# Gated linear recurrence layer, then banded attention layer, with norms and residuals

A Trainium2 kernel in raw Bass, and a series of changes to it. Each change is traced through the code, then its result is given.

The kernel runs two layers over 1024 tokens of width 1024. The first is a gated linear recurrence computed head by head, and the second is attention over bands of keys with sinks; each ends in an output projection, an RMS norm and a residual sum in `mixed`. For projections the tensor engine multiplies operands that are split into a high and a low part, accumulating them in `proj_ps` (PSUM banks 0 to 3); it puts all other products in `mix_ps` (banks 4 to 7). The scalar engine makes high parts, exponentials and copies out of PSUM, the vector engine makes low parts, normalisations and sums, the sync queue loads weights, and the gpsimd queue moves residuals and result tiles. Every engine runs its own program, and only counted semaphores order one against another.

## The inputs

The reference program's inputs, by name, type and shape:

~~~text
x: float32 [1, 1024, 1024]
norm_pre: float32 [2, 1024]
norm_post: float32 [2, 1024]
a_w_in: float32 [1, 1024, 4096]
a_lb_logits: float32 [1, 1024]
a_norm: float32 [1, 1024]
a_w_out: float32 [1, 1024, 1024]
b_w_in: float32 [1, 1024, 2304]
b_sinks: float32 [1, 16]
b_w_out: float32 [1, 1024, 1024]
~~~

## The kernel

This version passes the check below. Parts that the changes do not touch are left out, as marked.

~~~python
from collections import namedtuple
import numpy as np
import concourse.bass as bass
from concourse import mybir
F32 = mybir.dt.float32
F32R = mybir.dt.float32r
I32 = mybir.dt.int32
ALU = mybir.AluOpType
ACT = mybir.ActivationFunctionType
AX_X = mybir.AxisListType.X
P = 128
D = 1024
T = 1024
KB = D // P
X_SLOTS = 4
TB = T // P
HALF = 512
EPS = 1e-6
CHUNK = 64
NCH = T // CHUNK
NPAIR = NCH // 2
SUB = 16
HEADS = D // P
A_BLOCKS = 4
A_COLUMN = (D, 0, 3 * D, 2 * D)
DH = 64
KV = 2
NJ = 4
B_KV_BLOCKS = 2
GATE_COLUMN = D + 2 * KV * DH
MASKED = -1.0e30
FIRST_A = 0
FIRST_B = FIRST_A + A_BLOCKS * HEADS
EARLY = (HEADS - 1, 2 * (NJ - 1))
BLK_B = A_BLOCKS * HEADS
BLK_END = BLK_B + B_KV_BLOCKS + 4 * NJ
def build(nc, x, norm_pre, norm_post, a_w_in, a_lb_logits, a_norm, a_w_out, b_w_in, b_sinks,
# ... lines 38 to 46 left out
    KIB = 1024
# ... lines 48 to 72 left out
    def zoned(zone):
        off = [zone]
        def take(name, shape, dt=F32):
            t = sb(name, shape, dt, offset=off[0])
            off[0] += int(np.prod(shape[1:])) * 4
            return t
        return take
# ... lines 80 to 121 left out
    woB_hi, woB_lo = z("woB_hi", [P, KB, D], F32R), z("woB_lo", [P, KB, D], F32R)
    woB_raw = sb("woB_raw", [P, KB, D], offset=zone2 + 32 * KIB)
    z = zoned(zone2 + 64 * KIB)
    gain_post = z("gain_post", [P, D])
    gain_pre = z("gain_pre", [P, D])
    y_norm = z("y_norm", [P, 2, D])
    z = zoned(zone2 + 64 * KIB)
    bias = z("bias", [P, NJ, 4 * P])
    gain_last = z("gain_last", [P, D])
    ps = nc.alloc_psum_tensor("ps", [P, 8, HALF], F32)
    proj_ps = [ps[:, 0:2, :], ps[:, 2:4, :]]
    mix_ps = [ps[:, 4:6, :], ps[:, 6:8, :]]
    def flat(ap):
        return ap.rearrange("p a b -> p (a b)")
    names = """
        ident_loaded const_loaded gain_in_loaded gains_loaded bias_loaded gain_last_loaded k_both_loaded resid_stored out_stored
        x_in_loaded0 x_in_loaded1 x_in_loaded2 x_in_loaded3 x_in_loaded4 x_in_loaded5 x_in_loaded6
        x_in_loaded7 raw_loaded0 raw_loaded1 resid_loaded0 resid_loaded1
        ones_set zeros_set keep_ones keep_set cols_set
        bound_shifted bound_exped bound_inverse bound_prob bound_ready bound_logged
        in_squared in_logged in_rms_ready in_scaled in_turned in_hi_ready in_lo_ready
        hi_ready lo_ready block_done last_half out_w_hi out_w_even_lo out_w_odd_lo
        out_w_loaded0 out_w_loaded1 out_w_loaded2 out_w_loaded3 out_w_loaded4 out_w_loaded5 out_w_loaded6 out_w_loaded7
        f_abs f_exp f_log f_neg_ready f_neg_exp f_neg_log log_f_ready log_nf_ready k_gate_ready
        log_f_full b_ready silu_q_ready gate_ready val_ready val_turned val_tok_ready
        k_dec_turned k_dec_tok_ready d3_ready e3q_ready e3k_ready q3_ready k3_ready d21_ready e21_ready
        k2_ready k1_ready dq1_ready eq1_ready q1_ready eb_ready dkd_ready ekd_ready decay_ready
        pair_decay_ready q_dec_b_ready q_dec_ready k_dec_a_ready k_dec_ready
        level3_done level2_done level1_done level0_done level3_kept level2_kept level1_kept level0_kept
        update_done state_step o_done o_squared square_hi_ready square_lo_ready mean_done mean_logged rstd_ready o_scaled mixed_ready
        early_hi_ready early_lo_ready mix_hi_ready mix_lo_ready out_tile_done y_squared y_logged y_rms y_scaled x1_ready
# ... lines 153 to 158 left out
    S = namedtuple("Semaphores", names)(*(nc.alloc_semaphore(n) for n in names))
# ... lines 160 to 165 left out
    def low_part(layer, m):
        return (S.out_w_odd_lo if m % 2 else S.out_w_even_lo), 4 * layer + m // 2 + 1
    def out_part(w, m):
        half, k = m // 4, m % 4 * 2
        return w[:, k:k + 2, half * HALF:(half + 1) * HALF]
    def first(value):
        return isinstance(value, int) and value == 0
    def row_tile(dram, t):
        return dram[0, ds(t * P, P), :].rearrange("p (k n) -> p k n", k=KB)
    def mixed_tile(t):
        return mixed[:, :, ds(t * P, P)]
    def gain_row(gains, layer):
        return gains[layer, :].partition_broadcast(P)
    def chunks(buf):
        return buf[:].rearrange("p (n c) -> p n c", c=CHUNK)
    def by_chunk(banks):
        return flat(banks).rearrange("p (n c) -> p n c", c=CHUNK)
    def halves(buf):
        return buf[:].rearrange("p (r e c) -> p r e c", e=2, c=CHUNK)
    def subs(buf):
        return buf[:].rearrange("p (n c) -> p n c", c=SUB)
    mix_flat = [flat(m) for m in mix_ps]
    with nc.Block() as block:
        @block.sync
        def _(sp):
            a_cols = a_w_in[0].rearrange("(k p) n -> p k n", p=P)
            b_cols = b_w_in[0].rearrange("(k p) n -> p k n", p=P)
            def load(slot, source, n):
                if not (isinstance(n, int) and n < 2):
                    sp.wait_ge(raw_loaded[slot], 16)
                    sp.wait_ge(S.lo_ready, n - 1)
                sp.dma_start(w_raw[:, slot], source).then_inc(raw_loaded[slot], 16)
            def a_head(h, first_block=0):
                for j in range(first_block, A_BLOCKS):
                    column = h * P + A_COLUMN[j]
                    if not first(h):
                        column = sp.snap(column)
                    load(j % 2, a_cols[:, :, ds(column, P)], h * A_BLOCKS + (FIRST_A + j))
            def out_weights(layer, w, w_raw_place):
                for m in range(KB):
                    half, k = m // 4, m % 4 * 2
                    if m == 0:
                        sp.wait_ge(S.last_half, (HEADS, HEADS + NJ)[layer])
                    elif half and k == 0:
                        sp.wait_ge(S.block_done, (BLK_B, BLK_END)[layer])
                    sp.dma_start(out_part(w_raw_place, m),
                                 w[0, k * P:(k + 2) * P, half * HALF:(half + 1) * HALF]
                                 .rearrange("(a p) n -> p a n", p=P)).then_inc(out_w_loaded[m], 16)
            def load_x(t):
                sp.dma_start(x_in[:, t], x[0, t * P:(t + 1) * P, :]).then_inc(x_in_loaded[t], 16)
            load_x(0)
            sp.dma_start(gain_in[:], gain_row(norm_pre, 0)).then_inc(S.gain_in_loaded, 16)
            load_x(1)
            load(0, a_cols[:, :, ds(A_COLUMN[0], P)], FIRST_A)
            load_x(2)
            load(1, a_cols[:, :, ds(A_COLUMN[1], P)], FIRST_A + 1)
            load_x(3)
            a_head(0, 2)
            with sp.Fori(1, HEADS) as h:
                a_head(h)
            out_weights(0, a_w_out, woA_raw)
            load(0, b_cols[:, :, D:D + P], FIRST_B)
            load(1, b_cols[:, :, D + P:D + 2 * P], FIRST_B + 1)
            with sp.Fori(1, NJ + 1) as i:
                for j in range(4):
                    column = i * 2 * P + ((GATE_COLUMN if j < 2 else 0) + (j % 2) * P - 2 * P)
                    load(j % 2, b_cols[:, :, ds(column, P)], i * 4 + (FIRST_B - 2 + j))
            out_weights(1, b_w_out, woB_raw)
        @block.gpsimd
        def _(pool):
            pool.dma_start(ident[:], identity).then_inc(S.ident_loaded, 16)
            pool.dma_start(masks[:], score_masks).then_inc(S.const_loaded, 16)
            with nc.allow_non_contiguous_dma("columns of 1024 numbers"):
                pool.dma_start(lb_tmp[:], a_lb_logits[0].rearrange("(h p) -> p h", p=P))\
                    .then_inc(S.const_loaded, 16)
                pool.dma_start(gn_col[:], a_norm[0].rearrange("(h p) -> p h", p=P))\
                    .then_inc(S.const_loaded, 16)
                for blk in range(2):
                    pool.dma_start(sink[blk * DH:(blk + 1) * DH],
                                   b_sinks[0].rearrange("(j b e) -> b j e", j=NJ, b=2)[blk]
                                   .partition_broadcast(DH)).then_inc(S.const_loaded, 16)
            for t in range(X_SLOTS, TB):
                pool.wait_ge(S.in_scaled, t - X_SLOTS + 1)
                pool.dma_start(x_in[:, t % X_SLOTS], x[0, t * P:(t + 1) * P, :]).then_inc(x_in_loaded[t], 16)
# ... lines 250 to 258 left out
            pool.wait_ge(S.mixed_ready, HEADS)
            pool.dma_start(gain_post[:], gain_row(norm_post, 0)).then_inc(S.gains_loaded, 16)
            pool.dma_start(gain_pre[:], gain_row(norm_pre, 1)).then_inc(S.gains_loaded, 16)
            def load_resid(source, layer, t, slot):
                pool.wait_ge(S.mix_lo_ready, t + (TB * layer + 1))
                if not (isinstance(t, int) and t + layer < 2):
                    pool.wait_ge(resid_loaded[slot], (t - slot) * 8 + 64 * layer)
                pool.dma_start(mixed_tile(t), row_tile(source, t)).then_inc(resid_loaded[slot], 16)
            def store(target, layer, t, stored):
                pool.wait_ge(S.x1_ready, t + (TB * layer + 1))
                pool.dma_start(row_tile(target, t), mixed_tile(t)).then_inc(stored, 16)
            for slot in range(2):
                load_resid(x, 0, slot, slot)
# ... lines 272 to 275 left out
            for t in range(TB - 2, TB):
                store(x1_store, 0, t, S.resid_stored)
            pool.wait_ge(S.out_tile_done, TB)
            pool.memset(q_even[:], 0.0).then_inc(S.zeroB_set, 1)
            pool.memset(q_odd[:], 0.0).then_inc(S.zeroB_set, 1)
            pool.memset(k_band[:, 0, :], 0.0).then_inc(S.zeroB_set, 1)
            pool.memset(v_swap[:, 0, :], 0.0).then_inc(S.zeroB_set, 1)
            pool.wait_ge(S.h_turned, TB)
            pool.dma_start(bias[:], alibi).then_inc(S.bias_loaded, 16)
            pool.dma_start(gain_last[:], gain_row(norm_post, 1)).then_inc(S.gain_last_loaded, 16)
            pool.wait_ge(S.k_raw_ready, 1)
            for g in range(KV):
                for half in range(2):
                    pool.dma_start(k_both[half * DH:(half + 1) * DH, g, :], k_raw[g * DH:(g + 1) * DH, :])\
                        .then_inc(S.k_both_loaded, 16)
            pool.wait_ge(S.k_both_loaded, 16 * 4)
            pool.wait_ge(S.v_tok_ready, 1)
            pool.wait_ge(S.zeroB_set, 4)
# ... lines 294 to 306 left out
                if g:
                    pool.wait_ge(S.pv_done, g * 8)
                cols = slice(g * DH, (g + 1) * DH)
                pool.tensor_copy(v_band[:, 1:NCH:2, :], v_tok[:, :, cols])
                pool.tensor_copy(v_band[:, 0:NCH:2, :], v_swap[:, :, cols]).then_inc(S.v_band_ready, 2)
            for g in range(KV):
                bands(g)
            low_weights(1, woB_raw, woB_hi, woB_lo)
            pool.wait_ge(S.resid_stored, 16 * TB)
            for slot in range(2):
                load_resid(x1_store, 1, slot, slot)
            with pool.Fori(1, TB // 2) as i:
                for slot in range(2):
                    load_resid(x1_store, 1, i * 2 + slot, slot)
                    store(out, 1, i * 2 + (slot - 2), S.out_stored)
            for t in range(TB - 2, TB):
                store(out, 1, t, S.out_stored)
            pool.wait_ge(S.out_stored, 16 * TB)
        @block.tensor
        def _(pe):
            def turn(src, dst):
                for k in range(KB):
                    last = pe.transpose(dst[:, k * P:(k + 1) * P], src[:, k * P:(k + 1) * P], ident[:])
                return last
            def three_pass(dst, w_hi, w_lo, v_hi, v_lo, start, stop):
                pe.matmul(dst, w_hi, v_hi, start=start, stop=False)
                pe.matmul(dst, w_lo, v_hi, start=False, stop=False)
                return pe.matmul(dst, w_hi, v_lo, start=False, stop=stop)
            def project(slot, half, h_hi, h_lo, rows=range(KB)):
                toks = slice(half * HALF, (half + 1) * HALF)
                for k in rows:
                    last = three_pass(proj_ps[slot][:, half, :], split_hi[:, slot, k, :], split_lo[:, slot, k, :],
                                      h_hi[:, k, toks], h_lo[:, k, toks], k == 0, k == KB - 1)
                return last
            pe.wait_ge(S.ident_loaded, 16)
            def turn_in(t):
                pe.wait_ge(S.in_scaled, t + 1)
                turn(x_scaled[:, t % 2], mix_flat[t % 2]).then_inc(S.in_turned, 1)
# ... lines 345 to 355 left out
            for j in range(2):
                project(j, 1, hA_hi, hA_lo).then_inc(S.block_done, 1)
            pe.wait_ge(S.ones_set, 1)
            pe.wait_ge(S.zeros_set, 4)
            def turn_values(p):
                pe.wait_ge(S.val_ready, p + 1)
                turn(val, mix_flat[0]).then_inc(S.val_turned, 1)
            def turn_keys(p):
                pe.wait_ge(S.k_dec_ready, p + 1)
                turn(k_dec, mix_flat[1]).then_inc(S.k_dec_turned, 1)
# ... lines 366 to 370 left out
            def level3(p):
                pe.wait_ge(S.q3_ready, p + 1)
                pe.wait_ge(S.k3_ready, p + 1)
                pe.wait_ge(S.val_tok_ready, p + 1)
                level(k3, q3, mix_flat[0], S.level3_done)
            def updates(p):
                pe.wait_ge(S.val_tok_ready, p + 1)
                pe.wait_ge(S.k_dec_tok_ready, p + 1)
                for r in range(NPAIR - 1):
                    cols = slice(r * P, (r + 1) * P)
                    last = pe.matmul(mix_flat[1][:, cols], k_dec[:, cols], val[:, cols], start=True, stop=True)
                last.then_inc(S.update_done, 1)
            def level2(p):
                pe.wait_ge(S.k2_ready, p + 1)
                pe.wait_ge(S.level3_kept, p + 1)
                level(k2, q3, mix_flat[0], S.level2_done)
            def level1(p):
                pe.wait_ge(S.k1_ready, p + 1)
                pe.wait_ge(S.q1_ready, p + 1)
                pe.wait_ge(S.state_step, p * (NPAIR - 1) + (NPAIR - 1))
                level(k1, q1, mix_flat[1], S.level1_done)
            def level0(p):
                pe.wait_ge(S.k_dec_a_ready, p + 1)
                pe.wait_ge(S.q_dec_b_ready, p + 1)
                pe.wait_ge(S.level2_kept, p + 1)
                for r in range(NPAIR):
                    last = pe.matmul(mix_ps[0][0:CHUNK, 0, r * CHUNK:(r + 1) * CHUNK], k_dec_a[:, r, :],
                                     q_dec_b[:, r, :], start=True, stop=True)
                last.then_inc(S.level0_done, 1)
            def outputs(p):
                pe.wait_ge(S.level1_kept, p + 1)
                pe.wait_ge(S.level0_kept, p + 1)
                pe.wait_ge(S.q_dec_ready, p + 1)
                for r in range(NPAIR):
                    cols = slice(r * P, (r + 1) * P)
                    last = pe.matmul(mix_flat[1][:, cols], val[:, cols], scores[:, r, :], start=True, stop=r == 0)
                    if r:
                        last = pe.matmul(mix_flat[1][:, cols], state[:, r - 1, :], q_dec[:, cols],
                                         start=False, stop=True)
                last.then_inc(S.o_done, 1)
            def means(p):
                pe.wait_ge(S.square_lo_ready, p + 1)
                for half in range(2):
                    toks = slice(half * HALF, (half + 1) * HALF)
                    pe.matmul(mix_ps[0][:, half, :], ones[:], square_hi[:, toks], start=True, stop=False)
                    last = pe.matmul(mix_ps[0][:, half, :], ones[:], square_lo[:, toks], start=False, stop=True)
                last.then_inc(S.mean_done, 1)
            def head_projections(h, between, first_block=0):
                free = ((S.gate_ready, 0), (S.val_ready, 0), (S.log_nf_ready, 1), (S.silu_q_ready, 1))
                for j in range(first_block, A_BLOCKS):
# ... lines 421 to 426 left out
                    for half in range(2):
                        last = project(j % 2, half, hA_hi, hA_lo)
                        if half == 1:
                            last.then_inc(S.block_done, 1)
                        elif j == A_BLOCKS - 1:
                            last.then_inc(S.last_half, 1)
# ... lines 433 to 439 left out
            last_head = HEADS - 1
            def early(t, half, *rows):
                early_rows(0, t, half, range(*rows))
            def out_rows(layer, slot, half, rows):
                w_hi, w_lo = ((woA_hi, woA_lo), (woB_hi, woB_lo))[layer]
                cols = slice(half * HALF, (half + 1) * HALF)
                for k in rows:
                    last = three_pass(proj_ps[slot][:, half, :], split_hi[:, slot, k, :], split_lo[:, slot, k, :],
                                      w_hi[:, k, cols], w_lo[:, k, cols], k == 0, k == KB - 1)
                return last
            def early_rows(layer, t, half, rows):
                if rows[0] == 0 and half == 0:
                    pe.wait_ge(S.early_lo_ready, 2 * layer + t + 1)
                    banks = (((S.gate_ready, HEADS),), ((S.val_ready, HEADS),),
                             ((S.q_even_ready, 2 * NJ - 1), (S.q_odd_ready, 2 * NJ - 1)),
                             ((S.q_even_ready, 2 * NJ), (S.q_odd_ready, 2 * NJ)))[2 * layer + t]
                    for sem, value in banks:
                        pe.wait_ge(sem, value)
                for k in rows:
                    if t == 0 and k % 2 == 0:
                        pe.wait_ge(*low_part(layer, half * 4 + k // 2))
                    out_rows(layer, t, half, range(k, k + 1))
            def out_tile(layer, t, slot):
                pe.wait_ge(S.mix_lo_ready, t + (TB * layer + 1))
                pe.wait_ge(S.y_scaled, t + (TB * layer - 1))
                for half in range(2):
                    last = out_rows(layer, slot, half, range(KB))
                last.then_inc(S.out_tile_done, 1)
            def turn_h(t, slot):
                pe.wait_ge(S.h_scaled, t + 1)
                turn(y_norm[:, slot], mix_flat[slot]).then_inc(S.h_turned, 1)
            turn_values(last_head)
            turn_keys(last_head)
            early(0, 0, 0, 2)
            level3(last_head)
            updates(last_head)
            early(0, 0, 2, EARLY[0])
            level2(last_head)
            level1(last_head)
            early(0, 1, 0, 4)
            level0(last_head)
            early(0, 1, 4, 6)
            outputs(last_head)
            early(0, 1, 6, EARLY[0])
            early(1, 0, 0, 1)
            means(last_head)
            early(1, 0, 1, EARLY[0])
            early(1, 1, 0, 2)
            pe.wait_ge(S.mix_lo_ready, 1)
            for half in range(2):
                last = out_rows(0, 0, half, range(EARLY[0], KB))
            last.then_inc(S.out_tile_done, 1)
            pe.wait_ge(S.mix_lo_ready, 2)
            out_rows(0, 1, 0, range(EARLY[0], KB))
            out_rows(0, 1, 1, range(2, KB)).then_inc(S.out_tile_done, 1)
            with pe.Fori(1, TB // 2) as i:
                for slot in range(2):
                    out_tile(0, i * 2 + slot, slot)
                    turn_h(i * 2 + (slot - 2), slot)
            turn_h(TB - 2, 0)
            pe.wait_ge(S.lo_ready, FIRST_B + 1)
            pe.wait_ge(S.y_scaled, TB - 1)
            pe.wait_ge(S.h_lo_ready, TB // 2)
            project(0, 0, hB_hi, hB_lo)
            pe.wait_ge(S.lo_ready, FIRST_B + 2)
            pe.wait_ge(S.y_scaled, TB)
            project(1, 0, hB_hi, hB_lo, range(KB // 2))
            turn_h(TB - 1, 1)
            project(1, 0, hB_hi, hB_lo, range(KB // 2, KB))
            pe.wait_ge(S.h_lo_ready, TB)
            for slot in range(2):
                project(slot, 1, hB_hi, hB_lo).then_inc(S.block_done, 1)
            def logits_of(p, c):
                if c == 0:
                    pe.wait_ge(S.q_even_ready, p * 2 + 2)
                    pe.wait_ge(S.q_odd_ready, p * 2 + 2)
                    pe.wait_ge(S.k_band_ready, p + 1)
                else:
                    pe.wait_ge(S.biased, p * 4 + c)
                for n in range(4):
                    for e, q in enumerate((q_even, q_odd)):
                        col = (2 * n + e) * P
                        last = pe.matmul(mix_flat[0][:, col:col + P], q[:, 4 * c + n].rearrange("p b q -> p (b q)"),
                                         k_band[:, 4 * c + n, :],
                                         start=True, stop=True)
                last.then_inc(S.logits_done, 1)
            def turn_probs(p, c):
                pe.wait_ge(S.probs_ready, p * 4 + (c + 1))
                if c:
                    pe.wait_ge(S.o_ready, p * 4 + c)
                src = logits[:, c % 2].rearrange("p n e k -> p (n e k)")
                turn(src, mix_flat[1]).then_inc(S.probs_turned, 1)
            def values_of(p, c):
                pe.wait_ge(S.probs_t_ready, p * 4 + (c + 1))
                if c == 0:
                    pe.wait_ge(S.v_band_ready, p + 1)
                for n in range(4):
                    for e in range(2):
                        last = pe.matmul(mix_ps[1][e * DH:(e + 1) * DH, 0, n * P:(n + 1) * P],
                                         v_band[:, 4 * c + n, :], probs_t[:, n, e, :], start=True, stop=True)
                last.then_inc(S.pv_done, 1)
            def turn_v(p):
                pe.wait_ge(S.v_raw_ready, 1)
                turn(v_raw, mix_flat[1]).then_inc(S.v_turned, 1)
            def attn(*steps):
                return tuple((lambda p, f=f, c=c: f(p, c)) for f, c in steps)
# ... lines 546 to 549 left out
            def step_projections(i, between):
                for j in range(4):
                    pe.wait_ge(S.lo_ready, i * 4 + (FIRST_B + 3 + j))
                    if j < 2:
                        if first(i):
                            pe.wait_ge((S.k_raw_ready, S.v_raw_ready)[j], 1)
                        else:
                            pe.wait_ge(S.q_even_ready, i * 2 + (j - 1))
                            pe.wait_ge(S.q_odd_ready, i * 2 + (j - 1))
                    else:
                        pe.wait_ge(S.gate_ready, i * 2 + (HEADS + j - 1))
                    for quarter in range(4):
                        rows = range(quarter % 2 * (KB // 2), (quarter % 2 + 1) * (KB // 2))
                        last = project(j % 2, quarter // 2, hB_hi, hB_lo, rows)
                        if quarter == 3:
                            last.then_inc(S.block_done, 1)
                        elif quarter == 1 and j == 3:
                            last.then_inc(S.last_half, 1)
                        for step in between[4 * j + quarter]:
                            step(i - 1)
            step_projections(0, ((turn_v,),) + ((),) * 15)
            with pe.Fori(1, NJ) as i:
                step_projections(i, attention)
            p = NJ - 1
            logits_of(p, 0)
            early_rows(1, 0, 0, range(2))
            logits_of(p, 1)
            early_rows(1, 0, 0, range(2, EARLY[1]))
            turn_probs(p, 0)
            logits_of(p, 2)
            early_rows(1, 0, 1, range(EARLY[1]))
            values_of(p, 0)
            turn_probs(p, 1)
            logits_of(p, 3)
            early_rows(1, 1, 0, range(EARLY[1]))
            values_of(p, 1)
            pe.wait_ge(S.mix_lo_ready, TB + 1)
            for half in range(2):
                pe.wait_ge(*low_part(1, half * 4 + 3))
                last = out_rows(1, 0, half, range(EARLY[1], KB))
            last.then_inc(S.out_tile_done, 1)
            turn_probs(p, 2)
            pe.wait_ge(S.mix_lo_ready, TB + 2)
            out_rows(1, 1, 0, range(EARLY[1], KB))
            values_of(p, 2)
            out_rows(1, 1, 1, range(KB // 2))
            turn_probs(p, 3)
            out_rows(1, 1, 1, range(KB // 2, KB)).then_inc(S.out_tile_done, 1)
            values_of(p, 3)
            with pe.Fori(1, TB // 2) as i:
                out_tile(1, i * 2, 0)
                out_tile(1, i * 2 + 1, 1)
        @block.scalar
        def _(act):
            def exp_and_log():
                nc.scalar.preload_act_table_set("natural_log_exp_and_others")
# ... lines 606 to 621 left out
            def split_out_weights(layer, m, raw, w_hi):
                act.wait_ge(out_w_loaded[m], 16 * layer + 16)
                nc.scalar.copy(out_part(w_hi, m), out_part(raw, m)).then_inc(S.out_w_hi, 1)
# ... lines 625 to 648 left out
            def value_buffer(p):
                act.wait_ge(S.block_done, p * A_BLOCKS + A_BLOCKS)
                nc.scalar.copy(val[:], flat(proj_ps[1])).then_inc(S.val_ready, 1)
            def values_by_token(p):
                act.wait_ge(S.val_turned, p + 1)
                nc.scalar.copy(val[:], mix_flat[0]).then_inc(S.val_tok_ready, 1)
            def keys_by_token(p):
                act.wait_ge(S.k_dec_turned, p + 1)
                nc.scalar.copy(k_dec[:], mix_flat[1]).then_inc(S.k_dec_tok_ready, 1)
            def forget_gate(h):
                act.wait_ge(S.block_done, h * A_BLOCKS + 1)
                if not first(h):
                    act.wait_ge(S.q1_ready, h)
# ... lines 662 to 721 left out
                def next_block(j):
                    n = h * A_BLOCKS + j
                    split_block(n, j % 2, (S.block_done, n - 1) if not (first(h) and j < 2) else None)
# ... lines 725 to 751 left out
            def weights_a(*ms):
                for m in ms:
                    split_out_weights(0, m, woA_raw, woA_hi)
            def split_early(layer, t, free):
                for sem, value in free:
                    act.wait_ge(sem, value)
                rows = slice(0, EARLY[layer])
                nc.scalar.copy(split_hi[:, t, rows], mixed_tile(t)[:, rows]).then_inc(S.early_hi_ready, 1)
            def split_late(layer, t, done):
                act.wait_ge(*done)
                rows = slice(EARLY[layer], KB)
                nc.scalar.copy(split_hi[:, t, rows], mixed_tile(t)[:, rows]).then_inc(S.mix_hi_ready, 1)
            weights_a(0)
            value_buffer(last)
# ... lines 766 to 776 left out
            def split_mixed(layer, t, slot, free):
                for sem, value in free:
                    act.wait_ge(sem, value)
                nc.scalar.copy(split_hi[:, slot], mixed_tile(t)).then_inc(S.mix_hi_ready, 1)
            def norm_y(layer, t, slot, buffer):
                loaded = [(S.out_tile_done, t + (TB * layer + 1))]
                if not (isinstance(t, int) and t < 2):
                    loaded.append((S.h_turned, t - 1) if layer == 0 else (S.x1_ready, t + (TB - 1)))
                inverse_rms(flat(proj_ps[slot]), buffer[:, slot], slot, S.y_squared, S.y_logged, S.y_rms,
                            t + (TB * layer + 1), loaded)
            def high_h(t, slot):
                act.wait_ge(S.h_turned, t + 1)
                nc.scalar.copy(hB_hi[:, :, ds(t * P, P)], mix_flat[slot].rearrange("p (k n) -> p k n", k=KB))\
                    .then_inc(S.h_hi_ready, 1)
            def norm_x1(t, slot):
                inverse_rms(mixed_tile(t), y_norm[:, slot].rearrange("p (k n) -> p k n", k=KB), 2 + slot,
                            S.x1_squared, S.x1_logged, S.x1_rms, t + 1, [(S.x1_ready, t + 1)])
            split_late(0, 0, (S.mixed_ready, HEADS))
            split_late(0, 1, (S.mixed_ready, HEADS))
            split_mixed(0, 2, 0, ((S.out_tile_done, 1),))
            norm_y(0, 0, 0, y_norm)
            norm_x1(0, 0)
            norm_y(0, 1, 1, y_norm)
            norm_x1(1, 1)
            with act.Fori(1, TB // 2 - 1) as i:
                for slot in range(2):
                    t = i * 2 + slot
                    split_mixed(0, t + 1, 1 - slot, ((S.out_tile_done, t),))
                    norm_y(0, t, slot, y_norm)
                    high_h(t - 2, slot)
                    norm_x1(t, slot)
            split_mixed(0, TB - 1, 1, ((S.out_tile_done, TB - 2),))
            norm_y(0, TB - 2, 0, y_norm)
            high_h(TB - 4, 0)
            norm_x1(TB - 2, 0)
            split_block(FIRST_B, 0, (S.out_tile_done, TB - 1))
# ... lines 813 to 822 left out
            def next_blk(i, j):
                split_block(i * 4 + (FIRST_B + 2 + j), j % 2, (S.block_done, i * 4 + (BLK_B + j + 1)))
            def gate(i, blk):
                act.wait_ge(S.block_done, i * 4 + (BLK_B + 3 + blk))
                act.wait_ge(S.resid_stored, 16 * TB) if first(i) and blk == 0 else None
                nc.scalar.activation(mixed[:, ds(i * 2 + blk, 1), :].rearrange("p a n -> p (a n)"),
                                     flat(proj_ps[blk]), ACT.Silu).then_inc(S.gate_ready, 1)
            def even_queries(i, blk):
                act.wait_ge(S.zeroB_set, 4)
                act.wait_ge(S.block_done, i * 4 + (BLK_B + 5 + blk))
                if blk == 0 and not first(i):
                    act.wait_ge(S.logits_done, i * 4)
                nc.scalar.activation(q_even[0:DH, :, blk, :], by_chunk(proj_ps[blk])[0:DH], ACT.Copy, scale=DH ** -0.5)\
                    .then_inc(S.q_even_ready, 1)
            def exp_logits(p, c):
                act.wait_ge(S.sink_shifted, p * 4 + (c + 1))
                buf = c % 2
                nc.scalar.activation(sink_exp[:, buf], sink_exp[:, buf], ACT.Exp)
                for n in range(4):
                    for e in range(2):
                        row = n * 2 + e
                        last = nc.scalar.activation(logits[:, buf, n, e, :], logits[:, buf, n, e, :], ACT.Exp,
                                                    bias=neg_max[:, buf, row:row + 1],
                                                    accum_out=row_sum[:, buf, row:row + 1])
                last.then_inc(S.exped, 1)
            def probs_by_key(p, c):
                act.wait_ge(S.probs_turned, p * 4 + (c + 1))
                nc.scalar.copy(probs_t[:].rearrange("p n e k -> p (n e k)"), mix_flat[1])\
                    .then_inc(S.probs_t_ready, 1)
            X, C = exp_logits, probs_by_key
# ... lines 853 to 869 left out
                even_queries(i, 0)
                attend((C, 3))
            def values_by_token_b():
                act.wait_ge(S.v_turned, 1)
                nc.scalar.copy(v_tok[:].rearrange("p t d -> p (t d)"), mix_flat[1]).then_inc(S.v_tok_ready, 1)
            values_by_token_b()
            step(0, False, True)
            with act.Fori(1, NJ - 1) as i:
                step(i, True, True)
            step(NJ - 1, True, False)
            last = NJ - 1
            def weights_b(*ms):
                for m in ms:
                    split_out_weights(1, m, woB_raw, woB_hi)
            weights_b(0, 1)
            even_queries(last, 1)
            split_early(1, 0, ((S.o_ready, 4 * (NJ - 1)), (S.block_done, BLK_END - 1)))
            weights_b(2, 3, 4, 5, 6)
            exp_logits(last, 0)
            exp_logits(last, 1)
            probs_by_key(last, 0)
            split_early(1, 1, ((S.block_done, BLK_END),))
            exp_logits(last, 2)
            split_late(1, 0, (S.o_ready, 4 * NJ - 3))
            split_late(1, 1, (S.o_ready, 4 * NJ - 3))
            probs_by_key(last, 1)
            weights_b(7)
            exp_logits(last, 3)
            probs_by_key(last, 2)
            norm_y(1, 0, 0, y_last)
            split_mixed(1, 2, 0, ((S.out_tile_done, TB + 1), (S.o_ready, 4 * NJ - 2)))
            probs_by_key(last, 3)
            norm_y(1, 1, 1, y_last)
            split_mixed(1, 3, 1, ((S.out_tile_done, TB + 2),))
            norm_y(1, 2, 0, y_last)
            act.wait_ge(S.o_ready, 4 * NJ)
            with act.Fori(2, TB // 2) as i:
                split_mixed(1, i * 2, 0, ((S.out_tile_done, i * 2 + (TB - 1)),))
                norm_y(1, i * 2 - 1, 1, y_last)
                split_mixed(1, i * 2 + 1, 1, ((S.out_tile_done, i * 2 + TB),))
                norm_y(1, i * 2, 0, y_last)
            norm_y(1, TB - 1, 1, y_last)
        @block.vector
        def _(dve):
# ... lines 914 to 918 left out
            def split_out_weights(layer, m, raw, w_hi, w_lo):
                dve.wait_ge(S.out_w_hi, KB * layer + m + 1)
                v.tensor_tensor(out_part(w_lo, m), out_part(raw, m), out_part(w_hi, m).bitcast(F32), ALU.subtract)\
                    .then_inc(S.out_w_even_lo, 1)
# ... lines 923 to 926 left out
            v.memset(chunks(scan_keep)[:, :, 0:1], 0.0).then_inc(S.keep_set, 1)
            dve.wait_ge(S.gain_in_loaded, 16)
            def scale_in(t):
                slot = t % 2
# ... lines 931 to 944 left out
            low_in(TB - 1)
            dve.wait_ge(S.const_loaded, 16 * 5)
            v.tensor_tensor(lb_tmp[:], lb_tmp[:], lb_tmp[:], ALU.subtract).then_inc(S.bound_shifted, 1)
            dve.wait_ge(S.bound_exped, 1)
# ... lines 949 to 965 left out
            def states(p):
                dve.wait_ge(S.update_done, p + 1)
                for r in range(NPAIR - 1):
# ... lines 969 to 971 left out
                    else:
                        dve.wait_ge(S.state_step, p * (NPAIR - 1) + r)
                        v.scalar_tensor_tensor(state[:, r, :], state[:, r - 1, :], pair_decay[:, r:r + 1], update,
                                               ALU.mult, ALU.add).then_inc(S.state_step, 1)
            def forget_gate(h):
                f = flat(proj_ps[0])
                dve.wait_ge(S.block_done, h * A_BLOCKS + 1)
                dve.wait_ge(S.f_abs, h + 1)
                v.tensor_scalar(tmp3[:], f, -1.0, 40.0, ALU.mult, ALU.min).then_inc(S.f_neg_ready, 1)
# ... lines 981 to 993 left out
            HC = CHUNK // 2
# ... lines 995 to 1095 left out
            last = HEADS - 1
            def split_early(layer, t):
                dve.wait_ge(S.early_hi_ready, 2 * layer + t + 1)
                rows = slice(0, EARLY[layer])
                v.tensor_tensor(split_lo[:, t, rows], mixed_tile(t)[:, rows], split_hi[:, t, rows].bitcast(F32),
                                ALU.subtract).then_inc(S.early_lo_ready, 1)
            def split_late(layer, t):
                dve.wait_ge(S.mix_hi_ready, TB * layer + t + 1)
                rows = slice(EARLY[layer], KB)
                v.tensor_tensor(split_lo[:, t, rows], mixed_tile(t)[:, rows], split_hi[:, t, rows].bitcast(F32),
                                ALU.subtract).then_inc(S.mix_lo_ready, 1)
            def weights_a(m):
                split_out_weights(0, m, woA_raw, woA_hi, woA_lo)
# ... lines 1109 to 1116 left out
            keep(2, 1, S.level1_done, S.level1_kept, last)
            split_early(0, 1)
            square_low(last)
            norm_and_gate(last)
            def split_mixed(layer, t, slot):
                dve.wait_ge(S.mix_hi_ready, t + (TB * layer + 1))
                v.tensor_tensor(split_lo[:, slot], mixed_tile(t), split_hi[:, slot].bitcast(F32), ALU.subtract)\
                    .then_inc(S.mix_lo_ready, 1)
            def add_y(layer, t, slot, buffer, gain):
                n = t + (TB * layer + 1)
                dve.wait_ge(S.y_rms, n)
                v.scalar_tensor_tensor(buffer[:, slot], flat(proj_ps[slot]), rms[:, slot:slot + 1], gain[:],
                                       ALU.mult, ALU.mult).then_inc(S.y_scaled, 1)
                dve.wait_ge(S.y_scaled, n)
                dve.wait_ge(resid_loaded[slot], (t - slot) * 8 + (64 * layer + 16))
                v.tensor_tensor(mixed_tile(t), buffer[:, slot].rearrange("p (k n) -> p k n", k=KB), mixed_tile(t),
                                ALU.add).then_inc(S.x1_ready, 1)
            def low_h(t, slot):
                dve.wait_ge(S.h_hi_ready, t + 1)
                cols = ds(t * P, P)
                v.tensor_tensor(hB_lo[:, :, cols], mix_flat[slot].rearrange("p (k n) -> p k n", k=KB),
                                hB_hi[:, :, cols].bitcast(F32), ALU.subtract).then_inc(S.h_lo_ready, 1)
            def scale_h(t, slot):
                dve.wait_ge(S.x1_rms, t + 1)
                v.scalar_tensor_tensor(y_norm[:, slot].rearrange("p (k n) -> p k n", k=KB), mixed_tile(t),
                                       rms[:, 2 + slot:3 + slot], gain_pre[:].rearrange("p (k n) -> p k n", k=KB),
                                       ALU.mult, ALU.mult).then_inc(S.h_scaled, 1)
            split_late(0, 0)
            split_late(0, 1)
            dve.wait_ge(S.gains_loaded, 32)
            split_mixed(0, 2, 0)
            add_y(0, 0, 0, y_norm, gain_post)
# ... lines 1149 to 1170 left out
            split_block(FIRST_B + 3, 1)
            dve.wait_ge(S.bias_loaded, 16)
            dve.wait_ge(S.sinks_negated, 1)
            def odd_queries(i, blk):
                dve.wait_ge(S.zeroB_set, 4)
                dve.wait_ge(S.block_done, i * 4 + (BLK_B + 5 + blk))
                if blk == 0 and not first(i):
                    dve.wait_ge(S.logits_done, i * 4)
# ... lines 1179 to 1200 left out
            def normalise(p, c):
                n, buf = p * 4 + (c + 1), c % 2
                by_row = logits[:, buf].rearrange("p n e k -> p (n e) k")
                dve.wait_ge(S.exped, n)
                v.tensor_tensor(row_sum[:, buf], row_sum[:, buf], sink_exp[:, buf], ALU.add).then_inc(S.sum_ready, 1)
                dve.wait_ge(S.sum_ready, n)
                v.reciprocal(row_sum[:, buf], row_sum[:, buf]).then_inc(S.inverse_ready, 1)
# ... lines 1208 to 1210 left out
            def gate_output(p, c):
                dve.wait_ge(S.pv_done, p * 4 + (c + 1))
                dve.wait_ge(S.gate_ready, p * 2 + (HEADS + 2))
                for blk in range(2):
# ... lines 1215 to 1217 left out
                    last = v.tensor_tensor(dst, src, dst, ALU.mult)
                last.then_inc(S.o_ready, 1)
            M, N, G = shift, normalise, gate_output
            def step(i, previous, following):
# ... lines 1222 to 1241 left out
            def weights_b(m):
                split_out_weights(1, m, woB_raw, woB_hi, woB_lo)
# ... lines 1244 to 1300 left out
def kernel(**inputs):
# ... lines 1302 to 1308 left out
    handles = [nc.dram_tensor(f"in_{n}", a.shape, mybir.dt.from_np(a.dtype), kind="ExternalInput").ap()
               for n, a in arrays.items()]
    out = nc.dram_tensor("out", (1, T, D), F32, kind="ExternalOutput").ap()
    x1_store = nc.dram_tensor("x1_store", (1, T, D), F32).ap()
# ... lines 1313 to 1316 left out
~~~

## The check

Each version is built for the chip and then run in the instruction-level simulator with its race detector on. The run must end, and the outputs must be finite and agree with the reference within bounds. A version can fail by a data race (a PSUM bank conflict among them), a semaphore race, a deadlock, NaN or inf, wrong values, a read of memory that it has not written, or a refusal by the build. The simulator fills memory that was never written with NaN and refuses most reads of bytes that still belong to an earlier tile.

## Change 1, to the kernel above

This one passes the check and is taken as given; some later changes start from it.

~~~diff
--- before.py
+++ after.py
@@ -134,7 +134,7 @@
     def flat(ap):
         return ap.rearrange("p a b -> p (a b)")
     names = """
-        ident_loaded const_loaded gain_in_loaded gains_loaded bias_loaded gain_last_loaded k_both_loaded resid_stored out_stored
+        ident_loaded const_loaded gain_in_loaded gains_loaded bias_loaded gain_last_loaded k_both_loaded resid_stored out_stored last_stored
         x_in_loaded0 x_in_loaded1 x_in_loaded2 x_in_loaded3 x_in_loaded4 x_in_loaded5 x_in_loaded6
         x_in_loaded7 raw_loaded0 raw_loaded1 resid_loaded0 resid_loaded1
         ones_set zeros_set keep_ones keep_set cols_set
@@ -231,6 +231,12 @@
                     column = i * 2 * P + ((GATE_COLUMN if j < 2 else 0) + (j % 2) * P - 2 * P)
                     load(j % 2, b_cols[:, :, ds(column, P)], i * 4 + (FIRST_B - 2 + j))
             out_weights(1, b_w_out, woB_raw)
+            tokens = slice((TB - 1) * P, T)
+            for half in range(2):
+                k = slice(half * KB // 2, (half + 1) * KB // 2)
+                sp.wait_ge(S.x1_ready, 2 * TB + half)
+                sp.dma_start(row_tile(out, TB - 1)[:, k], mixed[:, k, tokens]).then_inc(S.last_stored, 16)
+            sp.wait_ge(S.last_stored, 32)
         @block.gpsimd
         def _(pool):
             pool.dma_start(ident[:], identity).then_inc(S.ident_loaded, 16)
@@ -319,9 +325,8 @@
                 for slot in range(2):
                     load_resid(x1_store, 1, i * 2 + slot, slot)
                     store(out, 1, i * 2 + (slot - 2), S.out_stored)
-            for t in range(TB - 2, TB):
-                store(out, 1, t, S.out_stored)
-            pool.wait_ge(S.out_stored, 16 * TB)
+            store(out, 1, TB - 2, S.out_stored)
+            pool.wait_ge(S.out_stored, 16 * (TB - 1))
         @block.tensor
         def _(pe):
             def turn(src, dst):
@@ -473,25 +478,26 @@
             early(0, 0, 0, 2)
             level3(last_head)
             updates(last_head)
-            early(0, 0, 2, EARLY[0])
+            early(0, 0, 2, 5)
             level2(last_head)
             level1(last_head)
-            early(0, 1, 0, 4)
+            early(0, 0, 5, EARLY[0])
+            early(0, 1, 0, 2)
             level0(last_head)
-            early(0, 1, 4, 6)
+            early(0, 1, 2, 4)
             outputs(last_head)
-            early(0, 1, 6, EARLY[0])
-            early(1, 0, 0, 1)
+            early(0, 1, 4, EARLY[0])
+            early(1, 0, 0, 3)
             means(last_head)
-            early(1, 0, 1, EARLY[0])
-            early(1, 1, 0, 2)
+            early(1, 0, 3, EARLY[0])
+            early(1, 1, 0, 4)
             pe.wait_ge(S.mix_lo_ready, 1)
             for half in range(2):
                 last = out_rows(0, 0, half, range(EARLY[0], KB))
             last.then_inc(S.out_tile_done, 1)
             pe.wait_ge(S.mix_lo_ready, 2)
             out_rows(0, 1, 0, range(EARLY[0], KB))
-            out_rows(0, 1, 1, range(2, KB)).then_inc(S.out_tile_done, 1)
+            out_rows(0, 1, 1, range(4, KB)).then_inc(S.out_tile_done, 1)
             with pe.Fori(1, TB // 2) as i:
                 for slot in range(2):
                     out_tile(0, i * 2 + slot, slot)
@@ -575,10 +581,12 @@
             early_rows(1, 0, 0, range(2))
             logits_of(p, 1)
             early_rows(1, 0, 0, range(2, EARLY[1]))
+            early_rows(1, 0, 1, range(2))
             turn_probs(p, 0)
             logits_of(p, 2)
-            early_rows(1, 0, 1, range(EARLY[1]))
+            early_rows(1, 0, 1, range(2, EARLY[1] - 1))
             values_of(p, 0)
+            early_rows(1, 0, 1, range(EARLY[1] - 1, EARLY[1]))
             turn_probs(p, 1)
             logits_of(p, 3)
             early_rows(1, 1, 0, range(EARLY[1]))
@@ -1129,8 +1137,12 @@
                                        ALU.mult, ALU.mult).then_inc(S.y_scaled, 1)
                 dve.wait_ge(S.y_scaled, n)
                 dve.wait_ge(resid_loaded[slot], (t - slot) * 8 + (64 * layer + 16))
-                v.tensor_tensor(mixed_tile(t), buffer[:, slot].rearrange("p (k n) -> p k n", k=KB), mixed_tile(t),
-                                ALU.add).then_inc(S.x1_ready, 1)
+                scaled = buffer[:, slot].rearrange("p (k n) -> p k n", k=KB)
+                parts = 2 if isinstance(t, int) and t + TB * layer == 2 * TB - 1 else 1
+                for part in range(parts):
+                    k = slice(part * KB // parts, (part + 1) * KB // parts)
+                    v.tensor_tensor(mixed_tile(t)[:, k], scaled[:, k], mixed_tile(t)[:, k], ALU.add)\
+                        .then_inc(S.x1_ready, 1)
             def low_h(t, slot):
                 dve.wait_ge(S.h_hi_ready, t + 1)
                 cols = ds(t * P, P)
~~~

## Change 2, on top of change 1

~~~diff
--- before.py
+++ after.py
@@ -325,8 +325,9 @@
                 for slot in range(2):
                     load_resid(x1_store, 1, i * 2 + slot, slot)
                     store(out, 1, i * 2 + (slot - 2), S.out_stored)
-            store(out, 1, TB - 2, S.out_stored)
-            pool.wait_ge(S.out_stored, 16 * (TB - 1))
+            for t in range(TB - 2, TB):
+                store(out, 1, t, S.out_stored)
+            pool.wait_ge(S.out_stored, 16 * TB)
         @block.tensor
         def _(pe):
             def turn(src, dst):
~~~

The change makes the gpsimd queue store tile `TB - 1` of `out` as well, and wait for `out_stored` at `16 * TB`, while the sync queue's two half stores stay. Two things are to be checked: whether `x1_ready` at `2 * TB` means that all of `mixed_tile(TB - 1)` is written, and whether the two queues' writes to the same rows of `out` are ordered.

`add_y` runs once per tile and layer, and its last call, t = 7 in layer 1, takes `parts = 2`. The 15 calls before it bring `x1_ready` to 15, the sum over `k` 0 to 3 brings it to 16, and the sum over `k` 4 to 7 to 17; the sync queue's `2 * TB + half` asks for exactly 16 and 17. The added `store(out, 1, t, S.out_stored)` for t = 7 waits for 7 + 9 = 16 and then reads all eight `k` of `mixed_tile(t)`. No wait orders its read of `k` 4 to 7 behind the vector engine's second write, so that read of `mixed` is a data race.

The sync halves write the rows of tile 7 in `out` after 16 and 17, and the gpsimd store writes the same rows after 16. Neither queue awaits the other's `last_stored` or `out_stored` before issuing, so these writes are unordered too, a second fault. It comes later: it needs the gpsimd store's write, and that DMA reads `mixed` before it writes `out`.

Verdict: it fails with a data race.

Result: the version failed with a data race.

~~~text
RaceCondition: Single-core race (core 0)
READ(mixed_66) without proper synchronization with prior op WRITE(mixed_66) which is DVE instruction #589, but this READ is only synchronized with DVE instructions through #588. The current op is SDMA packets on SWDGE queue 0 (qPoolDynamic) engines 0,1,2,3,4,5,6,7,8,9,10,11,12,13,14,15 (#49 on engine 0).
Prior Instruction I-4319 : DVE TensorTensor out=[dt.float32@mixed_66_set+4992:[[8192, 128], [1024, 4], [1, 128]]] in=[dt.float32@y_last_77_set+1536:[[2048, 128], [1, 512]], dt.float32@mixed_66_set+4992:[[8192, 128], [1024, 4], [1, 128]]] op=AluOpType.add  update:S[x1_ready]++1
[cut]
~~~

## Change 3, on top of change 1

~~~diff
--- before.py
+++ after.py
@@ -497,7 +497,7 @@
             last.then_inc(S.out_tile_done, 1)
             pe.wait_ge(S.mix_lo_ready, 2)
             out_rows(0, 1, 0, range(EARLY[0], KB))
-            out_rows(0, 1, 1, range(4, KB)).then_inc(S.out_tile_done, 1)
+            out_rows(0, 1, 1, range(2, KB)).then_inc(S.out_tile_done, 1)
             with pe.Fori(1, TB // 2) as i:
                 for slot in range(2):
                     out_tile(0, i * 2 + slot, slot)
~~~

The change starts the final `out_rows(0, 1, 1, ...)` call of the second output tile at row 2 instead of row 4. Two things are to be checked: whether each row `k` enters the sum in `proj_ps[1][:, 1, :]` exactly once across `early(1, 1, ...)` and this call, and whether `mix_lo_ready` at 2 covers every `split_lo` row that the call reads.

In the version it starts from, `early(1, 0, 3, EARLY[0])` is followed by `early(1, 1, 0, 4)`, which adds rows 0, 1, 2 and 3 into `proj_ps[1][:, 1, :]`. `three_pass` is called with `k == 0` as its start flag, so only row 0 opens the group. The Trainium skill's PSUM page states that a matmul without the first flag adds wherever an element's `has_written` bit is set, as it is here once row 0's first matmul has written the element. The changed call covers `range(2, KB)`, rows 2 to 7, and none of them carries the flag. Rows 2 and 3 are therefore added a second time, three matmuls each, while rows 0, 1 and 4 to 7 enter once.

`mix_lo_ready` at 2 is raised by `split_late(0, 1)`, which writes row 7 of `split_lo[:, 1]`. Rows 0 to 6 come from `split_early(0, 1)`, awaited as `early_lo_ready` at 2 in `early(1, 0, 0, 3)`. Every operand is ready, so this place holds.

Columns 512 to 1023 of the second output tile carry the doubled rows. `norm_y(0, 1, 1, y_norm)` takes its mean square over them, and the wrong tile passes into layer 1.

Verdict: it gives wrong values.

Result: the version gave wrong values.

~~~text
output 0 (1, 1024, 1024): relative error 9.512e-02 (under 2e-2 is asked for); farthest at (0, 213, 810): 1.6491003036499023 for -0.9263348579406738
~~~

## Change 4, to the kernel above

~~~diff
--- before.py
+++ after.py
@@ -503,9 +503,8 @@
             project(0, 0, hB_hi, hB_lo)
             pe.wait_ge(S.lo_ready, FIRST_B + 2)
             pe.wait_ge(S.y_scaled, TB)
-            project(1, 0, hB_hi, hB_lo, range(KB // 2))
+            project(1, 0, hB_hi, hB_lo)
             turn_h(TB - 1, 1)
-            project(1, 0, hB_hi, hB_lo, range(KB // 2, KB))
             pe.wait_ge(S.h_lo_ready, TB)
             for slot in range(2):
                 project(slot, 1, hB_hi, hB_lo).then_inc(S.block_done, 1)
@@ -572,9 +571,8 @@
                 step_projections(i, attention)
             p = NJ - 1
             logits_of(p, 0)
-            early_rows(1, 0, 0, range(2))
             logits_of(p, 1)
-            early_rows(1, 0, 0, range(2, EARLY[1]))
+            early_rows(1, 0, 0, range(EARLY[1]))
             turn_probs(p, 0)
             logits_of(p, 2)
             early_rows(1, 0, 1, range(EARLY[1]))
@@ -583,6 +581,7 @@
             logits_of(p, 3)
             early_rows(1, 1, 0, range(EARLY[1]))
             values_of(p, 1)
+            turn_probs(p, 2)
             pe.wait_ge(S.mix_lo_ready, TB + 1)
             for half in range(2):
                 pe.wait_ge(*low_part(1, half * 4 + 3))
~~~

The change runs `project(1, 0, ...)` whole before `turn_h(TB - 1, 1)`, merges two `early_rows` calls after `logits_of(p, 1)`, and inserts `turn_probs(p, 2)` after `values_of(p, 1)`. Two things are to be checked: whether the waits before `project(1, 0, ...)` cover all rows it reads, and whether each `probs_turned` count that `probs_by_key` awaits stands for its own transpose in `mix_flat[1]`.

`project(1, 0, ...)` reads weight slot 1 and tokens 0 to 511, which are tiles 0 to 3. Before it stand `h_lo_ready` at 4, `lo_ready` at `FIRST_B + 2`, and `y_scaled` at 8, which frees `proj_ps[1]`. `turn_h(TB - 1, 1)` writes other banks and feeds only tile 7, so all eight rows are covered. The merged `early_rows` call keeps its own waits.

`probs_turned` stands at 12 when p = 3 begins. The old `turn_probs(p, 2)` behind the first output tile remains, so c = 0, 1, 2, 2, 3 raise it to 13 through 17. `probs_by_key(last, 2)` awaits 15, the first c = 2 transpose, and reads `mix_flat[1]`, banks 6 and 7. The second rewrites those banks after `probs_ready` at 15 and `o_ready` at 14, both met already. Its other predecessors, `mix_lo_ready` and `low_part`, rest on scalar work ahead of that copy.

Tensor write and scalar read of one bank are unordered, a PSUM collision. `probs_by_key(last, 3)` awaits 16, the repeated c = 2, a second fault later on the scalar queue.

Verdict: it fails with a data race.

Result: the version failed with a data race.

~~~text
PsumBankConflict: PSUM bank conflict (core 0): Activation READ(ps) and the earlier PE WRITE(ps) both use PSUM bank 6, partitions 0-31, and nothing orders them: the earlier instruction is PE instruction #3942 and engine Activation is only synchronized with PE instructions through #3926. Two engines may not access one 2048-byte PSUM bank within the same 32-partition quadrant at the same time, reads included and whether or not their bytes overlap (here partitions 0-127 on PE and 0-127 on Activation): the bank is one single-ported RAM per partition and the hardware does not arbitrate. On trn2 the NEFF runs to completion and NRT reports TRAINIUM_NC_ERROR_TYPE_PSUM_COLLISION (NRT_EXEC_COMPLETED_WITH_ERR, code 1004), a colliding read can return corrupted data and a colliding Activation or DVE write is mostly dropped; measured for every pairing of a PE write, an Activation read or write and a DVE read or write in one block, clean across quadrants and across banks. Order the two with a semaphore wait, or put them on different banks. (neuron-cc's scheduler fences such pairs, in a pass concourse does not run; Tile serializes the accesses to each PSUM bank.)
[cut]
~~~
